# A change to a kernel

A Trainium2 kernel in Tile. Each change is traced through the code before it is run; then its result is given, and at the end why.

## The reference

~~~python
import math
import jax, jax.numpy as jnp
from jax import lax
import numpy as np
D_MODEL = 1024
BATCH = 1
SEQ = 1024
DEPTH = 2
N_MIXERS = 2
N_HEADS = 16
HEAD_DIM = D_MODEL // N_HEADS
CONV_WIDTH = 3
BRANCHES = ((128, 1), (512, 4), (2048, 16))
NUM_BUCKETS = 32
MAX_DISTANCE = 2048
D_FF = ((8 * D_MODEL // 3 + 255) // 256) * 256
EPS = 1e-6
NEG_INF = -1e30
kernel_name = "hybrid_shortconv_dilated_attn_swiglu"
def rms_norm(x, g):
    xf = x.astype(jnp.float32)
    y = xf * lax.rsqrt(jnp.mean(xf * xf, axis=-1, keepdims=True) + EPS)
    return (y * g.astype(jnp.float32)).astype(x.dtype)
def t5_bucket(dist):
    exact = NUM_BUCKETS // 2
    df = jnp.maximum(dist, 1).astype(jnp.float32)
    large = exact + (jnp.log(df / exact) / math.log(MAX_DISTANCE / exact)
                     * (NUM_BUCKETS - exact)).astype(jnp.int32)
    large = jnp.minimum(large, NUM_BUCKETS - 1)
    return jnp.where(dist < exact, dist, large)
def short_conv_mixer(h, w_in, conv_k, w_out):
    b, c, u = jnp.split(h @ w_in, 3, axis=-1)
    y = lax.conv_general_dilated(
        c * u, conv_k[:, None, :].astype(u.dtype),
        window_strides=(1,), padding=[(CONV_WIDTH - 1, 0)],
        dimension_numbers=("NWC", "WIO", "NWC"),
        feature_group_count=D_MODEL)
    return (b * y) @ w_out
def dilated_branch(q, k, v, rel_bias, window, dilation):
    bsz, seq, nh, dh = q.shape
    blk = window // dilation
    L = seq // dilation
    nb = -(-L // blk)
    Lp = nb * blk
    def sub(t):
        t = t.reshape(bsz, L, dilation, nh, dh).transpose(0, 2, 1, 3, 4)
        t = jnp.pad(t, ((0, 0), (0, 0), (0, Lp - L), (0, 0), (0, 0)))
        return t.reshape(bsz, dilation, nb, blk, nh, dh)
    def with_prev(t):
        prev = jnp.pad(t, ((0, 0), (0, 0), (1, 0), (0, 0), (0, 0), (0, 0)))[:, :, :-1]
        return jnp.concatenate([prev, t], axis=3)
    qb = sub(q)
    kk = with_prev(sub(k))
    vv = with_prev(sub(v))
    s = jnp.einsum("brnqhd,brnkhd->brnhqk", qb, kk,
                   preferred_element_type=jnp.float32) * (HEAD_DIM ** -0.5)
    qi = jnp.arange(blk)[:, None]
    ki = jnp.arange(2 * blk)[None, :]
    rel = qi + blk - ki
    band = (rel >= 0) & (rel <= blk)
    valid_start = (jnp.arange(nb)[:, None, None] > 0) | (ki >= blk)[None]
    mask = band[None] & valid_start
    bias = rel_bias[t5_bucket(jnp.clip(rel, 0) * dilation)]
    s = s + bias.transpose(2, 0, 1).astype(jnp.float32)
    s = jnp.where(mask[:, None], s, NEG_INF)
    lse = jax.nn.logsumexp(s, axis=-1)
    p = jnp.exp(s - lse[..., None])
    o = jnp.einsum("brnhqk,brnkhd->brnqhd", p.astype(v.dtype), vv,
                   preferred_element_type=jnp.float32)
    o = o.reshape(bsz, dilation, Lp, nh, dh)[:, :, :L]
    o = o.transpose(0, 2, 1, 3, 4).reshape(bsz, seq, nh, dh)
    lse = lse.transpose(0, 1, 2, 4, 3).reshape(bsz, dilation, Lp, nh)[:, :, :L]
    lse = lse.transpose(0, 2, 1, 3).reshape(bsz, seq, nh)
    return o, lse
def dilated_attention_mixer(h, w_qkv, w_out, rel_bias):
    bsz, seq, _ = h.shape
    qkv = (h @ w_qkv).reshape(bsz, seq, 3, N_HEADS, HEAD_DIM)
    q, k, v = qkv[:, :, 0], qkv[:, :, 1], qkv[:, :, 2]
    outs, lses = [], []
    for window, dilation in BRANCHES:
        o, l = dilated_branch(q, k, v, rel_bias, window, dilation)
        outs.append(o)
        lses.append(l)
    alpha = jax.nn.softmax(jnp.stack(lses, axis=0), axis=0)
    o = jnp.sum(alpha[..., None] * jnp.stack(outs, axis=0), axis=0)
    return o.reshape(bsz, seq, D_MODEL).astype(h.dtype) @ w_out
def swiglu(h, w_gate, w_up, w_down):
    return (jax.nn.silu(h @ w_gate) * (h @ w_up)) @ w_down
def setup_inputs(seed: int = 0) -> dict:
    key = jax.random.key(seed)
    ks = jax.random.split(key, 14)
    n_conv = (DEPTH + 1) // 2
    n_attn = DEPTH // 2
    f32 = jnp.float32
    nrm = lambda k, shape, scale: jax.random.normal(k, shape, f32) * scale
    return {
        "x": nrm(ks[0], (BATCH, SEQ, D_MODEL), 1.0),
        "mix_norm": 1.0 + nrm(ks[1], (DEPTH, D_MODEL), 0.05),
        "ffn_norm": 1.0 + nrm(ks[2], (DEPTH, D_MODEL), 0.05),
        "final_norm": 1.0 + nrm(ks[3], (D_MODEL,), 0.05),
        "conv_w_in": nrm(ks[4], (n_conv, D_MODEL, 3 * D_MODEL), D_MODEL ** -0.5),
        "conv_kernel": nrm(ks[5], (n_conv, CONV_WIDTH, D_MODEL), CONV_WIDTH ** -0.5),
        "conv_w_out": nrm(ks[6], (n_conv, D_MODEL, D_MODEL), D_MODEL ** -0.5),
        "attn_w_qkv": nrm(ks[7], (n_attn, D_MODEL, 3 * D_MODEL), D_MODEL ** -0.5),
        "attn_w_out": nrm(ks[8], (n_attn, D_MODEL, D_MODEL), D_MODEL ** -0.5),
        "rel_bias": nrm(ks[9], (NUM_BUCKETS, N_HEADS), 0.2),
        "ffn_w_gate": nrm(ks[10], (DEPTH, D_MODEL, D_FF), D_MODEL ** -0.5),
        "ffn_w_up": nrm(ks[11], (DEPTH, D_MODEL, D_FF), D_MODEL ** -0.5),
        "ffn_w_down": nrm(ks[12], (DEPTH, D_FF, D_MODEL), D_FF ** -0.5),
    }
def reference(x, mix_norm, ffn_norm, final_norm, conv_w_in, conv_kernel, conv_w_out,
              attn_w_qkv, attn_w_out, rel_bias, ffn_w_gate, ffn_w_up, ffn_w_down):
    for i in range(DEPTH):
        h = rms_norm(x, mix_norm[i])
        j = i // N_MIXERS
        if i % N_MIXERS == 0:
            x = x + short_conv_mixer(h, conv_w_in[j], conv_kernel[j], conv_w_out[j])
        else:
            x = x + dilated_attention_mixer(h, attn_w_qkv[j], attn_w_out[j], rel_bias)
        h = rms_norm(x, ffn_norm[i])
        x = x + swiglu(h, ffn_w_gate[i], ffn_w_up[i], ffn_w_down[i])
    return rms_norm(x, final_norm)
_drawn_inputs = setup_inputs
def setup_inputs(seed=0):
    import zlib
    import numpy as np
    out = dict(_drawn_inputs(seed))
    spreads = {}
    factors = {'rel_bias': 3.245}
    for name, (base, spread) in spreads.items():
        noise = np.random.default_rng([zlib.crc32(name.encode()), seed]).standard_normal(out[name].shape)
        drawn = base * np.exp(spread * noise) if base else spread * noise
        out[name] = __import__('jax').numpy.asarray(drawn.astype(out[name].dtype))
    for name, factor in factors.items():
        out[name] = (out[name] * factor).astype(out[name].dtype)
    return out
~~~

## The kernel

This version passes the check below. Parts that the changes do not touch are left out, as marked.

~~~python
import math
from contextlib import ExitStack
import numpy as np
import concourse.bass as bass
import concourse.tile as tile
from concourse import bass_isa, mybir
from concourse._compat import with_exitstack
F32 = mybir.dt.float32
F32R = mybir.dt.float32r
AF = mybir.ActivationFunctionType
ALU = mybir.AluOpType
PSUM = bass.MemoryType.PSUM
DRAM = bass.MemoryType.DRAM
S = 1024
D = 1024
DF = 2816
H = 16
KT = D // 128
FT = DF // 128
HALF = 512
NPAIR = H // 2
EPS = 1e-6
NEG = -1e30
NBUCKET = 32
MAXDIST = 2048
CH = 3
NSP = 9
WINOGRAD = (1, 2, 6, 5, 7, 3, 4)
DOWN = [f for c in range(0, NSP, CH) for a in range(2) for f in range(2 * c + a, 2 * (c + CH), 2)]
DOWN += range(2 * NSP, FT)
PAGES = 41
SOFT = 4
# ... lines 33 to 40 left out
NG = G3 + 64
def t5_bucket(dist):
    exact = NBUCKET // 2
    df = np.maximum(dist, 1).astype(np.float32)
    large = exact + (np.log(df / np.float32(exact)) / np.float32(math.log(MAXDIST / exact))
                     * np.float32(NBUCKET - exact)).astype(np.int32)
    return np.where(dist < exact, dist, np.minimum(large, NBUCKET - 1))
def bucket_rows():
    oh = np.zeros((NBUCKET + 1, NG), np.float32)
    def put(col, steps, dilation, ok):
        oh[t5_bucket(np.array(steps * dilation))[()] if ok else NBUCKET, col] = 1.0
    for f in range(N1):
        e, a = f // A1 - 15, f % A1 - 7
# ... lines 54 to 56 left out
        e, a = f // A2 - 3, f % A2 - 31
        d = 4 * a + e
        put(G0 + N2 - 1 - f, d, 4, 0 <= d <= 128)
    for a in range(64):
        put(G3 + 63 - a, a, 16, True)
    return oh
def view(t, off, dims):
    return bass.AP(tensor=t.tensor, offset=t.offset + off, ap=[t.ap[0]] + [list(d) for d in dims])
@with_exitstack
def trunk(ctx: ExitStack, tc: tile.TileContext, x, gains_in, cwi, ck, cwo, wqkv, wo, relb,
          wg, wu, wd, oneh, ident, out):
    nc = tc.nc
    consts = ctx.enter_context(tc.tile_pool(name="consts", bufs=1))
    pages = ctx.enter_context(tc.tile_pool(name="pages", bufs=1))
    psum = ctx.enter_context(tc.tile_pool(name="psum", bufs=8, space=PSUM))
    dram = ctx.enter_context(tc.tile_pool(name="dram", bufs=1, space=DRAM))
    ctx.enter_context(tc.manual_schedule())
    def page(name, dt=F32):
        return pages.tile([128, 1024], dt, name=name, tag="page", bufs=PAGES)
    scope = {}
    def half_page(name, dt=F32):
        return scope["pool"].tile([128, 512], dt, name=name, tag="half", bufs=scope["halves"])
    def bank():
        return psum.tile([128, 512], F32, name="bank", tag="bank")
    def half(h):
        return slice(h * HALF, (h + 1) * HALF)
    gains = consts.tile([128, 5, KT], F32)
    taps = consts.tile([128, KT, 3], F32)
    ones = consts.tile([128, 128], F32)
    eye = consts.tile([128, 128], F32)
    eps = consts.tile([128, 1], F32)
    zcol = consts.tile([128, 2, 1], F32)
    def split(src, dst=None):
        w = src.shape[1]
        if dst is None:
            if w <= HALF:
                t = page("w", F32R)
                dst = t[:, :w], t[:, HALF:HALF + w]
            else:
                dst = page("w_hi", F32R)[:, :w], page("w_lo", F32R)[:, :w]
        hi, lo = dst
        nc.scalar.activation(hi, src, AF.Copy)
        nc.vector.tensor_tensor(out=lo, in0=src, in1=hi, op=ALU.subtract)
        return hi, lo
    raw_src, raw_tile, raw_state = [], {}, [0]
    ops, made, op_state = [], {}, [0, 0]
    def load_raw(upto):
        while raw_state[0] < min(upto + 1, len(raw_src)):
            i = raw_state[0]
            raw_tile[i] = page("raw")
            nc.sync.dma_start(raw_tile[i][:, :raw_src[i].shape[1]], raw_src[i])
            raw_state[0] += 1
    def get_raw(i, ahead=2):
        load_raw(i + ahead)
        return raw_tile[i]
    def ensure(upto):
        while op_state[0] < min(upto + 1, len(ops)):
            made[op_state[0]] = ops[op_state[0]][1]()
            op_state[0] += 1
    def take(key, ahead=1):
        i = op_state[1]
        assert ops[i][0] == key, (ops[i][0], key)
        ensure(i + ahead)
        op_state[1] += 1
        return made.pop(i)
    def add_slab(key, src):
        i = len(raw_src)
        raw_src.append(src)
        ops.append((key, lambda: split(get_raw(i)[:, :src.shape[1]])))
    def add_pair(u, src0, src1, eng, ahead):
        i = len(raw_src)
        raw_src.extend((src0, src1))
        t = {}
        w = src0.shape[1] // 2
        def combo(a, b, op):
            c = half_page("combo")[:, :w]
            eng.tensor_tensor(out=c, in0=a, in1=b, op=op)
            return c
        def raw(m, n, h):
            load_raw(i + ahead(m))
            return raw_tile[i + n][:, h * w:h * w + w]
        def s2():
            t["s1"] = combo(raw(6, 1, 0), raw(6, 1, 1), ALU.add)
            t["s2"] = combo(t["s1"], raw(6, 0, 0), ALU.subtract)
            return split(t["s2"])
        make = {
            1: lambda: split(raw(1, 0, 0)), 2: lambda: split(raw(2, 0, 1)),
            6: s2, 5: lambda: split(t.pop("s1")),
            7: lambda: split(combo(raw(7, 0, 0), raw(7, 1, 0), ALU.subtract)), 4: lambda: split(raw(4, 1, 1)),
            3: lambda: split(combo(raw(3, 0, 1), t.pop("s2"), ALU.subtract)),
        }
        return {m: (("m", u, m), f) for m, f in make.items()}
    for j in range(KT):
        for part in (1, 2, 0):
            add_slab(("ci", j, part), cwi[part * KT + j])
        if j in (4, KT - 1):
            g = j // 5
            for n in range(KT):
                add_slab(("co", g, n), cwo[n][:, g * 512:(g + 1) * 512])
    def ffn_order():
        order = [(0, 1), (1, 1), (0, 2), (1, 2), (2, 1), (2, 2), (0, 6), (0, 7), (0, 5), (0, 4), (0, 3),
                 (1, 6), (1, 5), (1, 7), (2, 6), (1, 4), (1, 3), (2, 5), (2, 7), (3, 1), (3, 2), (2, 4), (2, 3)]
        for u in range(3, FT - 1):
            order += [(u, 6), (u, 5), (u, 7), (u + 1, 1), (u + 1, 2)]
            if u < FT - 2:
                order += [(u, 4), (u, 3)]
        u = FT - 1
        return order + [(u, 6), (u - 1, 4), (u, 5), (u, 7), (u - 1, 3), (u, 4), (u, 3)]
    def ffn_slabs(i):
        units = []
        for u in range(FT):
            w = (wg, wu)[u % 2][i]
            units.append(add_pair((i, u), w[u - u % 2], w[u - u % 2 + 1], nc.vector,
                                  lambda m, u=u: 1 if u < 2 else 3))
        ops.extend(units[u][m] for u, m in ffn_order())
        for c in range(0, NSP, CH):
            cols = slice(c * 256, (c + CH) * 256)
            for n in range(0, KT, 4):
                two = [add_pair((i, c, n + b), wd[i, n + b][:, cols], wd[i, n + b + 1][:, cols],
                                nc.gpsimd,
                                lambda m, b=b: (3, 3, 6, 6, 4, 4, 5)[m - 1] - b) for b in (0, 2)]
                ops.extend(t[m] for m in WINOGRAD for t in two)
        for n in range(KT):
            add_slab(("d", i, n), wd[i, n][:, NSP * 256:])
    ffn_slabs(0)
    for p in range(NPAIR):
        for part in (1, 0, 2):
            add_slab(("qkv", p, part), wqkv[part * KT + p])
    for g in range(2):
        for n in range(KT):
            add_slab(("ao", g, n), wo[n][:, g * 512:(g + 1) * 512])
    ffn_slabs(1)
    def product(w, ks, acts, banks):
        whi, wlo = w
        n = len(ks)
        for i, k in enumerate(ks):
            ahi, alo = acts[k]
            a = slice(i * 128, (i + 1) * 128)
            first, last = i == 0, i == n - 1
            for (c0, c1), b in banks.items():
                s = slice(c0, c1)
                b = b[:, :c1 - c0]
                nc.tensor.matmul(b, whi[:, a], ahi[:, s], start=first, stop=False)
                nc.tensor.matmul(b, whi[:, a], alo[:, s], start=False, stop=False)
                nc.tensor.matmul(b, wlo[:, a], ahi[:, s], start=False, stop=last)
            yield
    def run(*gens):
        for _ in zip(*gens):
            pass
        for g in gens:
            for _ in g:
                pass
    HALVES = ((0, HALF), (HALF, S))
    def two_banks():
        return {c: bank() for c in HALVES}
    def both(w, ks, acts):
        banks = two_banks()
        run(product(w, ks, acts, banks))
        return banks
    X = [None] * KT
    class Norm:
        def __init__(self, gi):
            self.g = gi
            self.h = {}
            self.acc = self.rstd = None
        def gain(self, k):
            return gains[:, self.g, k:k + 1]
        def square(self, k, c0=0, c1=S, eng=nc.vector):
            s = slice(c0, c1)
            if self.acc is None:
                self.acc = page("acc")
                self.rstd = page("rstd")
            if k == 0:
                nc.scalar.activation(self.acc[:, s], X[k][:, s], AF.Square)
            else:
                sq = page("sq")
                nc.scalar.activation(sq[:, s], X[k][:, s], AF.Square)
                eng.tensor_tensor(out=self.acc[:, s], in0=self.acc[:, s], in1=sq[:, s], op=ALU.add)
        def add(self, k):
            hi, lo = page("h_hi", F32R), page("h_lo", F32R)
            nc.scalar.activation(hi, X[k], AF.Identity, scale=self.gain(k))
            nc.vector.scalar_tensor_tensor(lo, X[k], self.gain(k), hi, op0=ALU.mult, op1=ALU.subtract)
            self.h[k] = (hi, lo)
            self.square(k)
        def stats(self, c0, c1):
            w = c1 - c0
            nt = w // 128
            b = bank()
            for t in range(nt):
                nc.tensor.matmul(b[:, t:t + 1], self.acc[:, c0 + 128 * t:c0 + 128 * t + 128], ones[:, 0:1],
                                 start=True, stop=True)
            r = consts.tile([128, KT], F32, name="r", tag="r", bufs=2)
            nc.scalar.activation(r[:, :nt], b[:, :nt], AF.Sqrt, scale=1.0 / D, bias=eps)
            nc.vector.reciprocal(r[:, :nt], r[:, :nt])
            diags = []
            for p0 in range(0, nt, 4):
                n = min(4, nt - p0)
                diag = half_page("diag")
                nc.vector.tensor_tensor(out=view(diag, 0, [[128, n], [1, 128]]),
                                        in0=view(eye, 0, [[0, n], [1, 128]]),
                                        in1=view(r, p0, [[1, n], [0, 128]]), op=ALU.mult)
                diags.append((c0 + 128 * p0, 128 * n, diag))
            yield
# ... lines 260 to 263 left out
    def add_to_x(n, banks):
        for (c0, c1), b in banks.items():
            nc.vector.tensor_tensor(out=X[n][:, c0:c1], in0=X[n][:, c0:c1], in1=b[:, :c1 - c0], op=ALU.add)
    tables = dram.tile([H, G3], F32, name="tables")
    def bias_tables():
        rel = consts.tile([NBUCKET + 1, H], F32, name="rel")
# ... lines 270 to 287 left out
        nc.vector.tensor_tensor(out=d, in0=b2, in1=b3, op=ALU.min)
        nc.vector.tensor_tensor(out=d, in0=d, in1=m, op=ALU.subtract)
        nc.scalar.activation(d, d, AF.Exp)
        nc.scalar.activation(d, d, AF.Ln, bias=1.0)
        nc.vector.tensor_tensor(out=b2, in0=m, in1=d, op=ALU.add)
        nc.gpsimd.dma_start(tables[:, 0:G0], t[0][:H, :G0])
        nc.gpsimd.dma_start(tables[:, G0:G3], t[1][:H, :N2])
    def conv(norm, group1):
        tab = bias_tables()
        z = {}
        for j in range(KT):
            groups = [page("groups") for h in range(2)]
            if j == 0:
# ... lines 301 to 307 left out
                for c in HALVES:
                    run(product(w, range(KT), norm.h, {c: pb[c]}))
                    run(stats)
            else:
                pc = both(take(("ci", j, 1)), range(KT), norm.h)
                pu = both(take(("ci", j, 2)), range(KT), norm.h)
            for h, k in enumerate(HALVES):
# ... lines 315 to 320 left out
                nc.gpsimd.tensor_copy(pad(groups[h], 1, 31), pad(groups[h], 512, 31))
                nc.gpsimd.tensor_copy(pad(groups[h], 0, 1), pad(groups[0], 543, 1) if h else zcol)
            ys = []
            for h in range(2):
                y = half_page("y")
                tap = lambda w: groups[h][:, 32 * w:32 * w + 512]
                nc.vector.tensor_scalar(y, tap(0), taps[:, j, 0:1], None, op0=ALU.mult)
                nc.vector.scalar_tensor_tensor(y, tap(1), taps[:, j, 1:2], y, op0=ALU.mult, op1=ALU.add)
                nc.vector.scalar_tensor_tensor(y, tap(2), taps[:, j, 2:3], y, op0=ALU.mult, op1=ALU.add)
                ys.append(y)
            if j:
# ... lines 332 to 346 left out
    def load_x(*ns):
        for n in ns:
            X[n] = page("x")
            nc.sync.dma_start(X[n], spill[n])
    class Swiglu:
        def __init__(self, i, norm):
            self.i, self.norm = i, norm
            self.b = {m: [None] * 4 for m in range(1, 8)}
            self.f, self.xg, self.xd = {}, {}, {}
        def scaled(self, n, h, t, x=None):
            rstd = self.norm.rstd[:, half(h)]
            if x is None:
                nc.vector.scalar_tensor_tensor(t, X[n][:, half(h)], self.norm.gain(n), rstd, op0=ALU.mult, op1=ALU.mult)
            else:
                nc.vector.tensor_tensor(out=t, in0=x, in1=rstd, op=ALU.mult)
            return t
        def hi(self, m, k, t, eng=nc.vector):
            p = page("b", F32R)
            self.b[m][k] = p[:, :HALF], p[:, HALF:]
            nc.scalar.activation(p[:, :HALF], t, AF.Copy)
            return lambda: eng.tensor_tensor(out=p[:, HALF:], in0=t, in1=p[:, :HALF], op=ALU.subtract)
        def first_half(self):
            lo = None
            for k in range(KT):
                t = self.scaled(k, 0, half_page("hcol"))
                if k < 4:
                    self.f[k] = t
                nxt = self.hi(1 + k // 4, k % 4, t)
                if lo:
                    lo()
                lo = nxt
                yield
            lo()
        def gained(self, n):
            t = X[n][:, half(0)]
            nc.scalar.activation(t, X[n][:, half(1)], AF.Identity, scale=self.norm.gain(n))
            self.xg[n] = t
            if n >= 4:
                self.xd[n - 4] = X[n - 4][:, half(1)]
                eng = nc.vector if n == KT - 1 else nc.gpsimd
                eng.tensor_tensor(out=self.xd[n - 4], in0=t, in1=self.xg[n - 4], op=ALU.subtract)
        def second_half(self):
            tt = lambda eng, out, a, b, op: eng.tensor_tensor(out=out, in0=a, in1=b, op=op)
            lo = lambda: None
            rstd = self.norm.rstd[:, half(1)]
            t2s = []
            for k in range(4):
                tt(nc.vector, self.xd[k], self.xd[k], rstd, ALU.mult)
                t2 = X[4 + k][:, half(1)]
                t2s.append(t2)
                tt(nc.vector, t2, self.xd[k], self.f[k], ALU.add)
                nxt = self.hi(6, k, t2)
                lo()
                lo = nxt
                if k == 1:
                    yield
            lo()
            yield
            los = [self.hi(7, k, self.xd[k]) for k in range(4)]
            for f in los:
                f()
            for k in range(4):
                tt(nc.gpsimd, self.xg[k], self.xg[k], rstd, ALU.mult)
            for k in range(4):
                tt(nc.gpsimd, self.xg[4 + k], self.xg[4 + k], rstd, ALU.mult)
                hi, lo = self.b[2][k]
                tt(nc.gpsimd, t2s[k], hi, t2s[k], ALU.subtract)
                tt(nc.gpsimd, t2s[k], t2s[k], lo, ALU.add)
            yield
            lo = lambda: None
            for k in range(4):
                tt(nc.vector, self.xg[k], self.xg[k], self.f[k], ALU.subtract)
                nxt = self.hi(5, k, self.xg[k])
                lo()
                lo = nxt
            lo()
            yield
            los = [self.hi(m, k, t) for k in range(4) for m, t in ((4, t2s[k]), (3, self.xg[4 + k]))]
            for f in los:
                f()
            X[:] = [None] * KT
        def mm(self, u, m, b, start=False, ahead=2):
            hi, lo = take(("m", (self.i,) + u, m), ahead)
            n = len(self.b[m])
            for k, (bhi, blo) in enumerate(self.b[m]):
                a = slice(k * 128, k * 128 + 128)
                nc.tensor.matmul(b, hi[:, a], bhi, start=start and k == 0, stop=False, skip_group_check=True)
                nc.tensor.matmul(b, hi[:, a], blo, start=False, stop=False, skip_group_check=True)
                nc.tensor.matmul(b, lo[:, a], bhi, start=False, stop=k == n - 1, skip_group_check=True)
        def hidden(self, filled):
            st, gate, quads = {}, {}, {}
            def out(u, c, v):
                if u % 2 == 0:
                    g = half_page("gate") if v.tensor.name in banks else v
                    nc.scalar.activation(g, v, AF.Silu)
                    gate[c] = g
                    return
                g = gate.pop(c)
                nc.vector.tensor_tensor(out=g, in0=v, in1=g, op=ALU.mult)
                if u // 2 >= NSP:
                    nc.gpsimd.dma_start(hid_dram[self.i][u - 1 + c[0]][:, half(c[1])], g)
                    return
                quads[c] = g
                if c != (0, 1):
                    m = {(0, 0): 1, (1, 0): 2, (1, 1): 3}[c]
                    nc.gpsimd.dma_start(part_dram[self.i][u // 2, m], g)
                    return
                t = {m: half_page("hsum") for m in (4, 5, 6, 7)}
                for m, a, b, op in ((5, quads[0, 1], quads[0, 0], ALU.subtract),
                                    (7, quads[1, 1], quads[0, 1], ALU.subtract),
                                    (6, t[7], quads[0, 0], ALU.add), (4, quads[1, 0], t[6], ALU.subtract)):
                    nc.gpsimd.tensor_tensor(out=t[m], in0=a, in1=b, op=op)
                for m in t:
                    nc.gpsimd.dma_start(part_dram[self.i][u // 2, m], t[m])
            def save(b):
                t = half_page("part")
                nc.scalar.activation(t, b, AF.Copy)
                return t
            def add(t, b):
                nc.vector.tensor_tensor(out=t, in0=t, in1=b, op=ALU.add)
                return t
            banks = set()
            def new_bank():
                b = bank()
                banks.add(b.tensor.name)
                return b
            for n, (u, m) in enumerate(ffn_order()):
                d = st.setdefault(u, {})
                if m == 1:
                    d["p"] = new_bank()
                    self.mm((u,), 1, d["p"], True)
                    d["u1"] = save(d["p"])
                elif m == 2:
                    q = new_bank()
                    self.mm((u,), 2, q, True)
                    d["q"] = q
                elif m == 6:
                    self.mm((u,), 6, d["p"])
                    d["u2"] = save(d["p"])
                elif m == 5:
                    d["r"] = new_bank()
                    self.mm((u,), 5, d["r"], True)
                elif m == 7:
                    self.mm((u,), 7, d["p"])
                    d["u3"] = save(d["p"])
                elif m == 4:
                    self.mm((u,), 4, d["p"])
                    out(u, (1, 0), d.pop("p"))
                else:
                    self.mm((u,), 3, d["r"])
                    out(u, (0, 1), add(d.pop("u2"), d.pop("r")))
                if m in (5, 7) and "u3" in d and "r" in d:
                    out(u, (1, 1), add(d.pop("u3"), d["r"]))
                if m == 2 and u > 2 or (u, m) == (0, 5):
                    for x in (u,) if u else (0, 1, 2):
                        out(x, (0, 0), add(st[x].pop("u1"), st[x].pop("q")))
                filled(n)
        def load(self, f, hid):
            t = page("hin")
            nc.sync.dma_start(t, hid_dram[self.i][f])
            hid[f] = split(t)
        def run(self, stats, last_step, after, final=None):
            prep = []
            base = op_state[1]
            def at(u, m):
                return base + ffn_order().index((u, m))
            def filled(n):
                if n == 0:
                    next(stats)
                    last_step()
                    ensure(at(2, 2))
                if n == 1:
                    run(stats)
                    prep.append(self.second_half())
                    next(prep[0])
                    ensure(at(0, 6))
                    next(prep[0])
                    ensure(at(0, 7))
                    next(prep[0])
                if n == 6:
                    next(prep[0])
                    ensure(at(0, 3))
                if n == 7:
                    next(prep[0], None)
                if ffn_order()[n][0] == FT - 1 and n >= at(FT - 1, 2) - base:
                    ensure(base + n + 2)
                    next(feed, None)
                if n == at(FT - 1, 7) - base:
                    load_x(0, 2)
                    ensure(at(FT - 1, 3) + 6)
            feed = self.feed(0)
            self.hidden(filled)
            for c in range(0, NSP, CH):
                self.down(c, 0, feed)
                feed = self.feed(c + CH) if c + CH < NSP else self.feed_last()
                self.down(c, 4, feed)
            ks = range(2 * NSP, FT)
            if final:
                final(("d", self.i), ks, self.hid)
                return
            for n in range(KT):
                add_to_x(n, both(take(("d", self.i, n)), ks, self.hid))
                after(n)
        def feed(self, c):
            tiles = None
            for m in WINOGRAD + (None,):
                new = None
                if m:
                    new = [half_page("hin") for k in range(CH)]
                    for k in range(CH):
                        nc.sync.dma_start(new[k], part_dram[self.i][c + k, m])
                if tiles:
                    lows = [self.hi(last, k, t, nc.gpsimd if c == 0 and k == 2 else nc.vector)
                            for k, t in enumerate(tiles)]
                    for lo in lows:
                        lo()
                tiles, last = new, m
                if m:
                    self.b[m] = [None] * CH
                    yield
        def feed_last(self):
            self.hid = {}
            for f in range(2 * NSP, FT):
                self.load(f, self.hid)
                yield
        def down(self, c, n, feed):
            p, r = {}, {}
            later = {2: (1,), 6: (3,), 5: (4,), 7: (6,), 3: (5,), 4: (7,)}
            def add(n, h, b):
                nc.vector.tensor_tensor(out=X[n][:, half(h)], in0=X[n][:, half(h)], in1=b, op=ALU.add)
            for m in WINOGRAD:
                for k in (n, n + 2):
                    if m == 1:
                        p[k] = bank()
                    if m == 5:
                        r[k] = bank()
                    b = bank() if m == 2 else r[k] if m in (3, 5) else p[k]
                    self.mm((c, k), m, b, m in (1, 2, 5), 4)
                    add(*{1: (k, 0), 2: (k, 0), 6: (k, 1), 5: (k + 1, 1), 7: (k + 1, 1), 3: (k, 1), 4: (k + 1, 0)}[m], b)
                next(feed, None)
                if c == n == 0:
                    load_x(*later.get(m, ()))
    def by_columns(key, ks, acts, pieces, each, between):
        w = {}
        for i, piece in enumerate(pieces):
            for n in range(KT):
                if i == n == 0:
                    w.update({m: take(key + (m,)) for m in range(4)})
                    ensure(op_state[1])
                    banks = {m: {piece: bank()} for m in range(4)}
                    run(*[product(w[m], ks, acts, banks[m]) for m in banks])
                elif i or n > 3:
                    if i == 0:
                        w[n] = take(key + (n,))
                    banks = {n: {piece: bank()}}
                    run(product(w[n], ks, acts, banks[n]))
                add_to_x(n, banks[n])
                each(n, piece)
                between(i, n)
    spill = [dram.tile([128, 1024], F32, name=f"spill{n}") for n in range(KT)]
    part_dram = [{(q, m): dram.tile([128, HALF], F32, name=f"part{i}_{q}_{m}") for q in range(NSP) for m in range(1, 8)}
                 for i in range(2)]
    hid_dram = [[dram.tile([128, 1024], F32, name=f"hid{i}_{f}")
                 for f in range(FT)] for i in range(2)]
    def into_ffn(i, norm):
        sw = Swiglu(i, norm)
        pre = []
        def step(k):
            next(pre[0], None)
            sw.gained(k)
        def group1(key, ks, acts):
            def between(j, n):
                nc.scalar.dma_start(spill[n][:, half(j)], X[n][:, half(j)])
                if j == 0:
                    return
                if n == 1:
                    pre.append(norm.stats(0, HALF))
                    next(pre[0])
                elif n == 2:
                    run(pre.pop())
                    pre.append(sw.first_half())
                elif n > 2:
                    for k in ((0, 1), (2, 3), (4, 5), (6,), ())[n - 3]:
# ... lines 630 to 632 left out
            by_columns((key, 1), ks, acts, HALVES,
                       lambda n, c: norm.square(n, *c, eng=nc.gpsimd if n < KT - 1 else nc.vector), between)
        def last_step():
            step(KT - 1)
            run(pre[0])
        return sw, group1, norm.stats(HALF, S), last_step
    def load_bias(h):
        t = scope["pool"].tile([128, L1 + L2], F32, name="bias", tag="bias", bufs=2)
        base = tables.offset + h * G3
        for r4 in range(4):
            nc.sync.dma_start(t[32 * r4:32 * r4 + 32, 0:L1],
                              bass.AP(tensor=tables.tensor, offset=base + A1 * r4, ap=[[4 * A1, 4], [1, 8], [1, L1]]))
        nc.sync.dma_start(t[:, L1:L1 + L2], bass.AP(tensor=tables.tensor, offset=base + G0,
                                                    ap=[[A2, 4], [1, 32], [1, L2]]))
        return t
    odram = [dram.tile([128, 1024], F32, name=f"odram{n}") for n in range(NPAIR)]
    def blk(j):
        return (j // 4) * HALF + (j % 4) * 8
    def attention(norm):
        KS, KB, QS, QLO, VT, VB = {}, {}, {}, {}, {}, {}
        vx = scope["pool"].tile([128, 16, 192], F32, name="vx", tag="vx", bufs=1)
        nc.vector.memset(vx[:, :, 64:128], 1.0)
        in_class = lambda t, off=0: view(t, off, [[32, 4], [128, 4], [1, 32]])
        def class_dst(t, h):
            return view(t, h * HALF, [[128, 4], [32, 4], [1, 32]])
        def to_blocks(dst, src):
            for h in range(2):
                nc.scalar.activation(view(dst, h * HALF, [[128, 4], [8, 16], [1, 8]]),
                                     view(src, h * HALF, [[8, 4], [32, 16], [1, 8]]), AF.Copy)
        parts = {}
        def qkv(p, first=False):
            parts[p] = {}
            held = []
            def evacuate(part, h, b):
# ... lines 667 to 676 left out
                if part == 1:
                    nc.vector.tensor_tensor(out=class_dst(t, 0), in0=in_class(b), in1=in_class(rstd), op=ALU.mult)
                else:
                    nc.vector.scalar_tensor_tensor(t, b, 0.125, rstd, op0=ALU.mult, op1=ALU.mult)
            stats = None
            for part in (1, 0, 2):
                w = take(("qkv", p, part))
                for h in range(2):
                    b = bank()
                    yield from product(w, range(KT), norm.h, {HALVES[h]: b})
                    held.append((part, h, b))
                    if first and (part, h) in ((0, 0), (0, 1)):
                        stats = stats or norm.stats(0, S)
                        next(stats, None)
                    if not first or part == 2 or (part, h) == (0, 1):
                        for e in held:
                            evacuate(*e)
                        held.clear()
                    yield
        def split_kq(p):
# ... lines 697 to 701 left out
            (ka, kb), (qa, qb) = KS[p], QS[p]
            sub = lambda out, a, b: nc.vector.tensor_tensor(out=out, in0=a, in1=b, op=ALU.subtract)
            copy = lambda out, a: nc.scalar.activation(out, a, AF.Copy)
            for h in range(2):
# ... lines 706 to 721 left out
        def transposes(p):
            v, vb = VT.pop(p), VB.pop(p)
            for g in range(4):
                b = bank()
                for i in range(4):
                    u = 4 * g + i
                    src = (vb if u < 8 else v)[:, u % 8 * 128:u % 8 * 128 + 128]
                    nc.tensor.transpose(b[:, i * 128:(i + 1) * 128], src, eye)
                for a in range(2):
                    nc.scalar.activation(vx[:, 4 * g:4 * g + 4, 128 * a:128 * a + 64],
                                         view(b, 64 * a, [[128, 4], [1, 64]]), AF.Copy)
                yield
        def scores(p, a, st):
# ... lines 735 to 740 left out
            def mm(o, k, u, qoff, qdims):
                k = k[:, u * 128:u * 128 + 128]
                nc.tensor.matmul(o, k, view(qs, qoff, qdims), start=True, stop=False)
                nc.tensor.matmul(o, k[part], view(q2, qoff, qdims), start=False, stop=True)
            kd = [[128, 4], [1, 32]]
            for c in range(2):
# ... lines 747 to 750 left out
                for ih in range(2):
                    nc.vector.tensor_tensor(out=view(lf, ih * HALF + 64 * c, [[128, 4], [32, 2], [1, 32]]),
                                            in0=view(b, 128 * ih, [[32, 4], [256, 2], [1, 32]]),
                                            in1=view(bias, L1 + L2 - 1 - 32 * ih, [[-A2, 4], [0, 2], [-1, 32]]),
                                            op=ALU.add)
                yield
            b = bank()
            for r4 in range(4):
                mm(b[:, 128 * r4:128 * r4 + 128], ks, 4 + r4, HALF + r4 * 32, kd)
            nc.vector.tensor_tensor(out=view(lh, 0, [[128, 4], [32, 4], [1, 32]]),
                                    in0=view(b, 0, [[32, 4], [128, 4], [1, 32]]),
                                    in1=view(bias, L1 + L2 - 1, [[-A2, 4], [0, 4], [-1, 32]]), op=ALU.add)
            m = page("m")
            st["m"] = m
            nc.vector.tensor_tensor(out=m[:, HALF:], in0=lf[:, HALF:], in1=lh, op=ALU.max)
            yield
            for j in range(0, 8, 2):
                b = bank()
                for i in range(2):
                    jj = j + i
                    if jj < 7:
                        mm(b[:, 256 * i:256 * i + 256], kb, jj,
                           blk(jj), [[blk(jj + 1) - blk(jj), 2], [32, 16], [1, 8]])
                    else:
                        mm(b[:, 256:384], kb, jj, blk(jj), [[32, 16], [1, 8]])
                nc.vector.tensor_tensor(out=view(ld, blk(j), [[32, 16], [8, 2], [1, 8]]),
                                        in0=view(b, 0, [[8, 16], [256, 2], [1, 8]]),
                                        in1=view(bias, L1 - 1, [[-A1, 16], [0, 2], [-1, 8]]), op=ALU.add)
                n = 2 if j < 6 else 1
                step = blk(j + 2) - blk(j + 1) if n == 2 else 8
                nc.vector.tensor_tensor(out=view(lp, blk(j + 1), [[32, 16], [step, n], [1, 8]]),
                                        in0=view(b, 128, [[8, 16], [256, n], [1, 8]]),
                                        in1=view(bias, L1 - 1 - 8, [[-A1, 16], [0, n], [-1, 8]]), op=ALU.add)
                if j == 2:
                    nc.vector.tensor_tensor(out=m[:, :HALF], in0=lf[:, :HALF], in1=ld[:, :HALF], op=ALU.max)
# ... lines 786 to 794 left out
        def softmax(st):
            lf, lh, ld, lp, mb = (st[n] for n in ("lf", "lh", "ld", "lp", "mb"))
            for dst, m in ((lf, mb), (lh, mb[:, HALF:]), (ld, mb),
                           (view(lp, 8, [[32, 16], [1, 24]]), view(mb, 8, [[32, 16], [1, 24]])),
                           (lp[:, HALF:], mb[:, HALF:])):
                nc.vector.tensor_tensor(out=dst, in0=dst, in1=m, op=ALU.subtract)
                nc.scalar.activation(dst, dst, AF.Exp)
                yield
# ... lines 803 to 807 left out
            def mm(ih, off, dims, u, rhs, first=False, last=False):
                nc.tensor.matmul(view(acc[ih], off, dims), vx[:, u, 64 * a:64 * a + 128], rhs,
                                 start=first, stop=last)
# ... lines 811 to 833 left out
        def finish(p):
            o, z = OZ.pop(p)
            for c in range(0, S, 256):
                q = slice(c, c + 256)
                nc.vector.reciprocal(z[:, q], z[:, q])
                nc.vector.tensor_tensor(out=o[:, q], in0=o[:, q], in1=z[:, q], op=ALU.mult)
                if p == NPAIR - 1 and c % HALF:
                    if c < HALF:
                        acts[p] = page("o_hi", F32R), page("o_lo", F32R)
# ... lines 843 to 848 left out
        def slot(n, dense, ndense, late=0):
            def other(k):
                for _ in range(k):
                    next(dense, None)
            p, a = divmod(n, 2)
            if n < H:
                new = dict(bias=bias.pop(n))
                sc = scores(p, a, new)
            else:
                sc = iter(())
            if n + 1 < H:
                bias[n + 1] = load_bias(n + 1)
            if n:
                q, b = divmod(n - 1, 2)
                if b == 0:
                    OZ[q] = tuple(scope["pool"].tile([128, 1024], F32, name=x, tag=x, bufs=1) for x in "oz")
                old = live.pop(n - 1)
                old.update(o=OZ[q][0], z=OZ[q][1])
                pv = values(q, b, old)
            else:
                pv = iter(())
            extra = iter(())
# ... lines 871 to 879 left out
            run(pv)
            if a == 1 and p + 1 < NPAIR:
                extra = split_kq(p + 1)
            if a == 0 and p:
                extra = finish(p - 1)
            turned = transposes(p) if a == 0 and n < H else iter(())
            left = max(ndense - used, 0)
            for i in range(8):
                next(turned, None)
                if a == 1 or i < FIN0 or i > SOFT:
                    next(extra, None)
                if i == SOFT:
# ... lines 892 to 898 left out
        def load_attended(ps):
            raw = {p: page("oin") for p in ps}
            for p in ps:
                nc.sync.dma_start(raw[p], odram[p])
            return raw
        def split_attended(raw):
            return {p: split(t) for p, t in raw.items()}
        def out_product(g, ps):
            acts = split_attended(load_attended(ps))
            for n in range(KT):
                w = take(("ao", g, n))
                X[n] = page("x")
                nc.sync.dma_start(X[n], spill[n])
                for c in HALVES:
                    b = bank()
                    yield from product(w, ps, acts, {c: b})
                    add_to_x(n, {c: b})
# ... lines 916 to 925 left out
        for p in range(NPAIR):
            last = p == NPAIR - 1
            dense = out_product(0, range(0, 4)) if last else qkv(p + 1)
            slot(2 * p, dense, 22 if last else 27, 7 if last else 0)
            slot(2 * p + 1, dense, 22 if last else 27)
            if not last:
                run(dense)
# ... lines 933 to 949 left out
    with tc.tile_pool(name="first", bufs=1) as scope["pool"]:
# ... lines 951 to 953 left out
        for n in range(KT):
            norm.add(n)
            if n == 1:
                ensure(1)
        sw, group1, *rest = into_ffn(0, Norm(2))
        conv(norm, group1)
        norm = Norm(1)
        sw.run(*rest, norm.add)
    with tc.tile_pool(name="second", bufs=1) as scope["pool"]:
        scope["halves"] = 8
        acts = attention(norm)
    with tc.tile_pool(name="third", bufs=1) as scope["pool"]:
# ... lines 966 to 969 left out
        def final(key, ks, hid):
            pieces = ((0, HALF), (HALF, 768), (768, S))
            def finish(i, ns):
                s = slice(*pieces[i])
                for n in ns:
                    nc.vector.scalar_tensor_tensor(X[n][:, s], X[n][:, s], norm.gain(n), norm.rstd[:, s],
                                                   op0=ALU.mult, op1=ALU.mult)
                    (nc.sync, nc.scalar)[n % 2].dma_start(out[n][:, s], X[n][:, s])
            stats = []
            def between(i, n):
                if i and n == 1:
                    stats.append(norm.stats(*pieces[i - 1]))
                    next(stats[0])
                elif i and n == 2:
                    run(stats.pop())
                elif i and n > 2:
                    finish(i - 1, ((0, 1), (2, 3), (4, 5), (6,), (7,))[n - 3])
            by_columns(key, ks, hid, pieces, lambda n, c: norm.square(n, *c), between)
# ... lines 988 to 990 left out
def layouts(i):
    def tiles(w):
        k, n = w.shape
        return w.reshape(k // 128, 128, n // 128, 128).transpose(2, 1, 0, 3).reshape(n // 128, 128, k)
    def cols(v):
        return v.reshape(-1, KT, 128).transpose(2, 0, 1)
    x = i["x"][0].T.reshape(D, 2, 32, 16).transpose(0, 1, 3, 2).reshape(KT, 128, S)
    gains = np.concatenate([i["mix_norm"], i["ffn_norm"], i["final_norm"][None]], 0)
    return dict(
# ... lines 1000 to 1006 left out
        ffn_w_up=np.stack([tiles(w) for w in i["ffn_w_up"]]),
        ffn_w_down=np.stack([tiles(w).reshape(KT, 128, FT, 128)[:, :, DOWN].reshape(KT, 128, DF) for w in i["ffn_w_down"]]),
        one_hot=bucket_rows(), identity=np.eye(128, dtype=np.float32),
    )
def kernel(**inputs):
# ... lines 1012 to 1015 left out
    for name, a in layouts({k: np.asarray(v) for k, v in inputs.items()}).items():
        arrays[f"in_{name}"] = np.ascontiguousarray(a)
        aps[name] = nc.dram_tensor(f"in_{name}", a.shape, mybir.dt.from_np(a.dtype), kind="ExternalInput").ap()
    out = nc.dram_tensor("out_0", (KT, 128, S), F32, kind="ExternalOutput").ap()
# ... lines 1020 to 1027 left out
~~~

## The check

Each version is built for the chip and then run in the instruction-level simulator with its race detector on. The run must end, and the outputs must be finite and agree with the reference within bounds. A version can fail by a data race, a semaphore race, a deadlock, NaN or inf, wrong values, a read of memory that it has not written, or a refusal by the build. The simulator fills memory that was never written with NaN and refuses most reads of bytes that still belong to an earlier tile. Tile gives a tile its slot at its first write; tiles of one tag take their slots in the order in which the code first writes them, while other ready work may be reordered; a deadlock over slots is found when the kernel is built.

## Change 1, to the kernel above

~~~diff
--- before.py
+++ after.py
@@ -154,9 +154,10 @@
             for n in range(KT):
                 add_slab(("co", g, n), cwo[n][:, g * 512:(g + 1) * 512])
     def ffn_order():
-        order = [(0, 1), (1, 1), (0, 2), (1, 2), (2, 1), (2, 2), (0, 6), (0, 7), (0, 5), (0, 4), (0, 3),
-                 (1, 6), (1, 5), (1, 7), (2, 6), (1, 4), (1, 3), (2, 5), (2, 7), (3, 1), (3, 2), (2, 4), (2, 3)]
-        for u in range(3, FT - 1):
+        order = [(0, 1), (1, 1), (0, 2), (1, 2), (2, 1), (2, 2), (3, 1), (3, 2), (0, 6), (0, 7), (0, 5), (0, 4), (0, 3),
+                 (1, 6), (1, 5), (1, 7), (2, 6), (1, 4), (1, 3), (2, 5), (2, 7), (3, 6), (2, 4), (2, 3),
+                 (3, 5), (3, 7), (4, 1), (4, 2), (3, 4), (3, 3)]
+        for u in range(4, FT - 1):
             order += [(u, 6), (u, 5), (u, 7), (u + 1, 1), (u + 1, 2)]
             if u < FT - 2:
                 order += [(u, 4), (u, 3)]
@@ -446,15 +447,15 @@
                 if u // 2 >= NSP:
                     nc.gpsimd.dma_start(hid_dram[self.i][u - 1 + c[0]][:, half(c[1])], g)
                     return
-                quads[c] = g
+                quads[u, c] = g
                 if c != (0, 1):
                     m = {(0, 0): 1, (1, 0): 2, (1, 1): 3}[c]
                     nc.gpsimd.dma_start(part_dram[self.i][u // 2, m], g)
                     return
+                b11, b12, b21, b22 = (quads.pop((u, q)) for q in ((0, 0), (0, 1), (1, 0), (1, 1)))
                 t = {m: half_page("hsum") for m in (4, 5, 6, 7)}
-                for m, a, b, op in ((5, quads[0, 1], quads[0, 0], ALU.subtract),
-                                    (7, quads[1, 1], quads[0, 1], ALU.subtract),
-                                    (6, t[7], quads[0, 0], ALU.add), (4, quads[1, 0], t[6], ALU.subtract)):
+                for m, a, b, op in ((5, b12, b11, ALU.subtract), (7, b22, b12, ALU.subtract),
+                                    (6, t[7], b11, ALU.add), (4, b21, t[6], ALU.subtract)):
                     nc.gpsimd.tensor_tensor(out=t[m], in0=a, in1=b, op=op)
                 for m in t:
                     nc.gpsimd.dma_start(part_dram[self.i][u // 2, m], t[m])
@@ -497,8 +498,8 @@
                     out(u, (0, 1), add(d.pop("u2"), d.pop("r")))
                 if m in (5, 7) and "u3" in d and "r" in d:
                     out(u, (1, 1), add(d.pop("u3"), d["r"]))
-                if m == 2 and u > 2 or (u, m) == (0, 5):
-                    for x in (u,) if u else (0, 1, 2):
+                if m == 2 and u > 3 or (u, m) in ((0, 6), (0, 5)):
+                    for x in (u,) if u else (0,) if m == 6 else (1, 2, 3):
                         out(x, (0, 0), add(st[x].pop("u1"), st[x].pop("q")))
                 filled(n)
         def load(self, f, hid):
@@ -523,10 +524,10 @@
                     next(prep[0])
                     ensure(at(0, 7))
                     next(prep[0])
-                if n == 6:
+                if n == 8:
                     next(prep[0])
                     ensure(at(0, 3))
-                if n == 7:
+                if n == 9:
                     next(prep[0], None)
                 if ffn_order()[n][0] == FT - 1 and n >= at(FT - 1, 2) - base:
                     ensure(base + n + 2)
~~~

### Trace

1. The diff, in order.
- `ffn_order`: (3,1),(3,2) move ahead of (0,6), and (3,6) ahead of (2,4); the loop starts at 4. Touches "bank" slots, "page" slots (raw, w, b) and the order of `ops`.
- `out`: `quads` is keyed by (u, c) and popped into b11, b12, b21, b22. Touches "half" tiles.
- `hidden`: the (0,0) quadrant is output for unit 0 at (0,6), for units 1, 2, 3 at (0,5), and for later units at their m == 2.
- `filled`: the `second_half` steps move from n = 6, 7 to n = 8, 9.

2. Is each product made once and in a legal order? Indices: 0 (0,1), 1 (1,1), 2 (0,2), 3 (1,2), 4 (2,1), 5 (2,2), 6 (3,1), 7 (3,2), 8 (0,6), 9 (0,7), 10 (0,5), 11 (0,4), 12 (0,3), 13 (1,6), 14 (1,5), 15 (1,7), 16 (2,6), 17 (1,4), 18 (1,3), 19 (2,5), 20 (2,7), 21 (3,6), 22 (2,4), 23 (2,3), 24 (3,5), 25 (3,7), 26 (4,1), 27 (4,2), 28 (3,4), 29 (3,3). Units 0 to 3 have seven products each and unit 4 its first two. The loop at u = 4 continues with (4,6). The last unit is untouched. `take` asserts keys, and `ops.extend` uses the same `ffn_order()`, so weights and uses agree.

3. Are the sums still right? `p` receives m = 1, 6, 7, 4 in every unit. `r` receives 5, then 3. For unit 3, m = 5 comes before 7, so `"u3" in d and "r" in d` fires at 25. For unit 0 it fires at 10. `combo` needs s1 before 5 and s2 before 3, with 6 first; all units comply.

4. Could `gate`, keyed only by c, mix units? (0,0): unit 0 stores at 8; at 10 unit 1 pops, unit 2 stores, unit 3 pops; unit 4 stores at 27. (1,1): 10, 15, 20, 25. (1,0): 11, 17, 22, 28. (0,1): 12, 18, 23, 29. Even and odd alternate each time.

5. Could unit 3's early quadrant overwrite unit 1's? At 10 both exist, and unit 1's sums are made at 18. The keys (1,(0,0)) and (3,(0,0)) differ, and `quads.pop((u, q))` finds (0,0), (1,0), (1,1) already stored. The four formulas give 5 = b12-b11, 7 = b22-b12, 6 = t7+b11, 4 = b21-t6, as before. Units with u // 2 >= 9 return earlier.

6. PSUM. Through index 7: p0, p1, q0, q1, p2, q2, p3, q3, eight banks. The printed stats bank has its reader before the later banks; the rest of `stats` is partly left out, but it is run to its end at n = 1. m = 6 and 7 of unit 0 reuse p0. At 10, r0 would be a ninth, but the add of q0 is emitted at 8 through `(0, 6)`. Live is then p0 to p3, q1 to q3, r0: eight. q1 to q3 go at 10, p0 at 11, r0 at 12. A middle trip (u = 4) holds p4, r4, p5, q5. Starting flags are whole-bank and each group has its own tile, so no group clears another's written-bits (the Trainium skill's PSUM page).

7. Operand timing in `second_half`. b[6] and b[7] are made at n = 1. b[5] is made at filled(8), before (0,5) at 10. b[4] and b[3] are made at filled(9), before 11 and 12. No product reads a `self.b[m]` still None.

8. Pages, filled(1). `ensure(at(0, 6))` now reaches 8 and `at(0, 7)` is 9. (3,1) loads raws through 6 + 3 = 9, so ten raws. Live in strict code order: X 8, rstd 1, b[1], b[2] 8, b[6] 4, b[7] 4, w for ops 2 to 9 8, raw 10: 43 against `PAGES = 41`. The old order gives 8 + 1 + 16 + 6 + 8 = 39. Does that close a cycle? Products 2 and 3 use only b[2], finished weights and fresh banks. They can run on TensorE while ScalarE waits for a page, and each frees one w page: 41.

9. Pages, filled(9). X[4..7] 4, b 20, w for ops 10 to 12 3, raws of units 1 to 4 8: 35. The eight new b[4], b[3] pages make 43; the old order gave 41 exactly. Product 10 needs b[5] and q0's old bank, both provided earlier, and frees one page. The eighth page can come from X[4]: its last readers are the first two low-part subtractions, which run on VectorE once their own ScalarE copies are done and wait for no later copy. They stand after the eighth copy in the code but on another engine. X[4] is then free and the eighth copy gets its page. There is no cycle if ready work on another engine may pass a tile waiting for a slot. A builder placing every instruction strictly in code order would stop here; this stays the main risk under `manual_schedule`.

10. Half pages. Before b[5], live are f 4, u1 4, s1, s2, u2: 11, one more than before. At 18: quads of unit 1 4, unit 3's one, hsum 4, u2, s1, s2; the old order held unit 2's gate in place of unit 3's quadrant. f is freed by the b[5] step. The size of "half" in the first pool is in omitted lines, so no total can be formed.

11. Later pages: b 28, raws of units 1 to 4 8, w 3: 39. By (4,1) units 1 and 2 are split, leaving raws of 3, 4, 5. The tail conditions use `at(...)` relative to `base` and follow the new list.

12. Weighing. Values, keys, banks and first reads close. The riskiest new access is the eighth page of b[4]/b[3] at n = 9. It is closed by the low-part subtraction in `hi`, which releases X[4] from another engine. The forecast is a pass, with a slot deadlock at build as the main alternative.

Verdict before the run: it passes the check (chance of passing: 60 in 100).

### Result

The version passed the check.

## Why change 1 passed

A near version gave wrong values:

~~~text
output 0 (1, 1024, 1024): relative error 1.663e-01 (under 2e-2 is asked for); farthest at (0, 4, 941): 0.5437864065170288 for -0.7022270560264587
~~~

From that version to this one:

~~~diff
--- before.py
+++ after.py
@@ -448,13 +448,13 @@
                     nc.gpsimd.dma_start(hid_dram[self.i][u - 1 + c[0]][:, half(c[1])], g)
                     return
-                quads[c] = g
+                quads[u, c] = g
                 if c != (0, 1):
                     m = {(0, 0): 1, (1, 0): 2, (1, 1): 3}[c]
                     nc.gpsimd.dma_start(part_dram[self.i][u // 2, m], g)
                     return
+                b11, b12, b21, b22 = (quads.pop((u, q)) for q in ((0, 0), (0, 1), (1, 0), (1, 1)))
                 t = {m: half_page("hsum") for m in (4, 5, 6, 7)}
-                for m, a, b, op in ((5, quads[0, 1], quads[0, 0], ALU.subtract),
-                                    (7, quads[1, 1], quads[0, 1], ALU.subtract),
-                                    (6, t[7], quads[0, 0], ALU.add), (4, quads[1, 0], t[6], ALU.subtract)):
+                for m, a, b, op in ((5, b12, b11, ALU.subtract), (7, b22, b12, ALU.subtract),
+                                    (6, t[7], b11, ALU.add), (4, b21, t[6], ALU.subtract)):
                     nc.gpsimd.tensor_tensor(out=t[m], in0=a, in1=b, op=op)
                 for m in t:
~~~

The easiest place to break is the early (0,0) quadrant. The change emits it for units 1, 2 and 3 at (0,5), index 10. Unit 1's four sums are formed only when its (0,1) quadrant arrives, at (1,3), index 18. Both units are odd, so both pass through `quads`.

The near version stored with `quads[c] = g`. At index 10 unit 3 therefore replaced unit 1's entry for (0,0). At index 18 `quads[0, 0]` was unit 3's tile, so sums 5, 6 and 4 of `part_dram[self.i][0, m]` were finite but wrong; 7 does not use that entry. Unit 3's own sums stayed right. This fits the message: relative error 1.663e-01, with no race and no NaN. The message names no tile, but these are the only lines that differ.

Here `quads[u, c] = g` and `quads.pop((u, q))` keep the units apart. The rule comes from the code: a dictionary key must separate every value alive at once. In the starting kernel the order protected the short key: (3,2) stood at index 20, after (1,3) at 16. `gate` can keep its short key, since even units store and odd units pop alternately for each c. No chip run is shown (not run).

The trace in hindsight. The forecast was right. Step 5 decided it: it asks whether unit 3 overwrites unit 1 and closes with the (u, c) keys; step 4 does the same for `gate`.

Step 10 is false twice in code order. "s1, s2, u2: 11" should be 10: taking (0,6) at index 8 already makes (0,5), which pops s1 before u2 is saved. "hsum 4, u2, s1, s2" at 18 also counts an s1 already popped, because taking index 17 already makes (2,5), which pops it; taking index 18 makes (2,7). The differences from the old order still hold.

Steps 8 and 9 recount correctly: 43 against 39, and 43 against 41. Their closing rested on a guess about how waiting tiles and other engines are scheduled; the pass settles that this kernel builds without a slot deadlock. The half-page space and the rest of `stats`, both in left-out lines, also proved harmless.

To carry over. When a reordering produces one unit's piece before an earlier unit's pieces are consumed, check every Python dictionary keyed without the unit, and list by index each store and its last read.
